# A change to a kernel

A Trainium2 kernel in raw Bass. Each change is traced through the code before it is run; then its result is given, and at the end why.

## The inputs

From the reference program:

~~~python
D_MODEL = 1024
BATCH = 1
SEQ = 256
DEPTH = 1
N_HEADS = 16
HEAD_DIM = 64
ATTN_W = N_HEADS * HEAD_DIM
Q_BLOCK = 128
LRU_W = D_MODEL
N_LRU_BLOCKS = 16
LRU_BLOCK = LRU_W // N_LRU_BLOCKS
CONV_W = 4
LRU_C = 8.0
N_BRANCHES = 2
IN_COLS = 3 * ATTN_W + N_HEADS + 2 * LRU_W + N_BRANCHES * D_MODEL
SPLITS = (ATTN_W, 2 * ATTN_W, 3 * ATTN_W, 3 * ATTN_W + N_HEADS,
          3 * ATTN_W + N_HEADS + LRU_W, 3 * ATTN_W + N_HEADS + 2 * LRU_W)
N_EXPERTS = 32
TOP_K = 4
D_EXPERT = D_MODEL
SWIGLU_ALPHA = 1.702
SWIGLU_LIMIT = 7.0
EXPERT_BLOCK = 256
RMS_EPS = 1e-6
kernel_name = "hybrid_fox_rglru_moe_block"
_drawn_inputs = setup_inputs
def setup_inputs(seed: int = 0) -> dict:
    key = jax.random.key(seed)
    ks = jax.random.split(key, 24)
    L, D, E, I = DEPTH, D_MODEL, N_EXPERTS, D_EXPERT
    nrm = lambda k, shape, s: jax.random.normal(k, shape, jnp.float32) * s
    u = jax.random.uniform(ks[9], (L, LRU_W), jnp.float32, 0.9, 0.999)
    p = u ** (1.0 / LRU_C)
    return {
        "x": nrm(ks[0], (BATCH, SEQ, D), 1.0),
        "norm1_scale": 1.0 + nrm(ks[1], (L, D), 0.02),
        "w_in": nrm(ks[2], (L, D, IN_COLS), D ** -0.5),
        "f_bias": 2.0 + nrm(ks[3], (L, N_HEADS), 0.5),
        "gate_bias": nrm(ks[4], (L, N_BRANCHES * D), 0.02),
        "conv_w": nrm(ks[5], (L, CONV_W, LRU_W), CONV_W ** -0.5),
        "conv_b": nrm(ks[6], (L, LRU_W), 0.02),
        "rg_wa": nrm(ks[7], (L, N_LRU_BLOCKS, LRU_BLOCK, LRU_BLOCK), LRU_BLOCK ** -0.5),
        "rg_ba": nrm(ks[8], (L, N_LRU_BLOCKS, LRU_BLOCK), 0.02),
        "rg_wx": nrm(ks[10], (L, N_LRU_BLOCKS, LRU_BLOCK, LRU_BLOCK), LRU_BLOCK ** -0.5),
        "rg_bx": nrm(ks[11], (L, N_LRU_BLOCKS, LRU_BLOCK), 0.02),
        "rg_lambda": jnp.log(p / (1.0 - p)),
        "w_attn_proj": nrm(ks[12], (L, ATTN_W, D), ATTN_W ** -0.5),
        "w_rec_proj": nrm(ks[13], (L, LRU_W, D), LRU_W ** -0.5),
        "w_out": nrm(ks[14], (L, D, D), D ** -0.5),
        "norm2_scale": 1.0 + nrm(ks[15], (L, D), 0.02),
        "router_w": nrm(ks[16], (L, D, E), D ** -0.5),
        "router_b": nrm(ks[17], (L, E), 0.01),
        "moe_w1": nrm(ks[18], (L, E, D, 2 * I), D ** -0.5),
        "moe_b1": nrm(ks[19], (L, E, 2 * I), 0.02),
        "moe_w2": nrm(ks[20], (L, E, I, D), I ** -0.5),
        "moe_b2": nrm(ks[21], (L, E, D), 0.02),
        "final_norm_scale": 1.0 + nrm(ks[22], (D,), 0.02),
    }
def setup_inputs(seed=0):
    import zlib
    import numpy as np
    out = dict(_drawn_inputs(seed))
    spreads = {}
    factors = {'gate_bias': 10.237,
     'rg_ba': 15.421,
     'rg_bx': 10.443,
     'moe_b1': 5.281,
     'moe_b2': 6.088,
     'final_norm_scale': 22.706}
    for name, (base, spread) in spreads.items():
        noise = np.random.default_rng([zlib.crc32(name.encode()), seed]).standard_normal(out[name].shape)
        drawn = base * np.exp(spread * noise) if base else spread * noise
        out[name] = __import__('jax').numpy.asarray(drawn.astype(out[name].dtype))
    for name, factor in factors.items():
        out[name] = (out[name] * factor).astype(out[name].dtype)
    return out
~~~

## The kernel

This version passes the check below. Parts that the changes do not touch are left out, as marked.

~~~python
import concourse.bass as bass
from concourse import mybir
from contextlib import ExitStack
fp32 = mybir.dt.float32
fp32r = mybir.dt.float32r
i32 = mybir.dt.int32
u32 = mybir.dt.uint32
ALU = mybir.AluOpType
ACT = mybir.ActivationFunctionType
AXX = mybir.AxisListType.X
P = 128
T = 256
TT = T // P
D = 1024
DC = D // P
HEADS = 16
DH = 64
PAIRS = HEADS // 2
CONV = 4
E = 32
TOPK = 4
EP = E // 2
CAP = 64
MAX_ROUNDS = T // CAP
HID = 2 * D
EPS = 1e-6
ALPHA = 1.702
LIMIT = 7.0
LRU_C = 8.0
NEG = -1.0e30
NOT_HERE = -1000.0
GELU_A = 0.044715
GELU_C = 0.7978845608028654
NB = 512
R = 6
SLOT = 4096
RAW = 3
HI = 3
LOW_X = 5
SLOTS = 8
# ... lines 41 to 45 left out
CH_X, CH_Q, CH_K, CH_V, CH_Y, CH_G, CH_AP, CH_RP, CH_O = 0, 2, 4, 6, 8, 10, 14, 16, 18
MIX_CHUNKS = 20
Y_STEPS, G_STEPS = (0, 1, 4, 5), (2, 3, 6, 7, 8, 9, 10, 11)
STEPS = len(Y_STEPS) + len(G_STEPS)
W1_CHUNKS = DC
W2_CHUNKS = DC // 2
PAIR_CHUNKS = W1_CHUNKS + W2_CHUNKS
TWO = 2 * PAIR_CHUNKS
assert TWO % SLOTS == 0
SLOT_OF = [(5, 7, 2, 6, 0, 3, 1, 4)[n % SLOTS] for n in range(TWO)]
U_XNT, U_X, U_Q, U_K, U_V, U_Y, U_G, U_AP, U_RP, U_O, U_XNT2 = 0, 4, 8, 12, 16, 20, 24, 32, 36, 40, 44
MIX_USES = 48
# ... lines 58 to 60 left out
def build(nc, x, norm1_scale, w_in, f_bias, gate_bias, conv_w, conv_b, rg_wa, rg_ba, rg_wx, rg_bx,
# ... lines 62 to 64 left out
    with ctx:
        def sb(name, shape, dt=fp32):
            return ctx.enter_context(nc.sbuf_tensor(name, shape, dt))
        def sem(name):
            return ctx.enter_context(nc.semaphore(name))
        def place(name, before_, shape):
            with ExitStack() as held:
                if before_:
                    held.enter_context(nc.sbuf_tensor(name + "_before", [P, before_], fp32))
                return held.enter_context(nc.sbuf_tensor(name, shape, fp32r))
# ... lines 75 to 78 left out
        ROW = 2048
# ... lines 80 to 87 left out
        def row(n):
            return arena[:, n, :]
        def by_token(ap):
            return ap.rearrange("p (t d) -> p t d", t=TT)
        def by_chan(ap):
            return ap.rearrange("p (c t) -> p c t", c=DC)
        xs = by_token(row(0))
# ... lines 95 to 98 left out
        squares = by_token(row(3))
# ... lines 100 to 122 left out
        lin = row(5)[:, 0:1024]
        gated = row(5)[:, 1024:2048]
        r6 = row(6)
        sel = r6[:, 0:256].rearrange("p (t s) -> p t s", t=TT)
        selG = r6[:, 256:512].rearrange("p (t s) -> p t s", t=TT)
        selGT = r6[:, 512:768].rearrange("p (t s) -> p t s", t=TT)
        oneh = r6[:, 768:1024].rearrange("p (t k e) -> p t k e", t=TT, k=TOPK)
        onehG = r6[:, 1024:1280].rearrange("p (t k e) -> p t k e", t=TT, k=TOPK)
        lg = r6[:, 1280:1344].rearrange("p (t e) -> p t e", t=TT)
        mask = r6[:, 1344:1408].rearrange("p (t e) -> p t e", t=TT)
        gateE = r6[:, 1408:1472].rearrange("p (t e) -> p t e", t=TT)
        posm = r6[:, 1472:1544].rearrange("p (t e) -> p t e", t=TT)
        top8 = r6[:, 1544:1560].rearrange("p (t k) -> p t k", t=TT)
        idx8 = r6[:, 1560:1576].rearrange("p (t k) -> p t k", t=TT).bitcast(u32)
        idxf = r6[:, 1576:1592].rearrange("p (t k) -> p t k", t=TT)
        gk = r6[:, 1592:1600].rearrange("p (t k) -> p t k", t=TT)
        rout = r6[:, 1600:1632]
        n2b = row(11)[:, 0:D]
        fnb = row(11)[:, 0:D]
        b1s = row(11)[0:8, D:D + NB]
        b2s = row(11)[32:36, D:D + NB]
        rw = row(11)[:, D + NB:D + NB + DC * E].rearrange("p (k e) -> p k e", k=DC)
        rb = row(11)[:, D + NB + DC * E:D + NB + DC * E + E]
        ident = sb("ident", [P, P])
        causal = sb("causal", [P, 3, P])
        before = sb("before", [P, P])
        ones = sb("ones", [P, P])
        slot_no = sb("slot_no", [P, CAP])
        expert_no = sb("expert_no", [P, E])
        pvT = sb("pvT", [P, PV_ROWS])
        pvH = sb("pvH", [P, PV_ROWS])
        sp = sb("sp", [P, 3, DC])
        fb = sb("fb", [HEADS, 1])
        negc_parts = ctx.enter_context(nc.sbuf_tensor("negc_parts", [P, T + P], fp32r))
        head_rows = ctx.enter_context(nc.sbuf_tensor("head_rows", [P, HEADS], fp32r))
        stat = sb("stat", [P, 3 * TT])
        sumsq = sb("sumsq", [P, TT, 2])
        eps = sb("eps", [P, 1])
        probs = sb("probs", [P, 2, 2, 3 * P])
        ftmp = probs[0:HEADS, :, :, :].rearrange("p a b c -> p (a b c)")
        negc = ftmp[:, 2 * T:2 * T + T + P]
        mx = sb("mx", [P, 2, 4])
        den = sb("den", [P, 2, 4])
        pT = sb("pT", [P, 2, 3 * P])
        rounds_i = sb("rounds_i", [P, 1], i32)
        bank = [ctx.enter_context(nc.psum_tensor(f"bank{i}", [P, NB], fp32)) for i in range(8)]
        H, G, Y = bank[0:4], bank[4:6], bank[6:8]
# ... lines 170 to 196 left out
        attn_ready, summed, merged_ready = sem("attn_ready"), sem("summed"), sem("merged_ready")
        ms_ready, xn_ready, pvT_ready, sp_ready = sem("ms_ready"), sem("xn_ready"), sem("pvT_ready"), sem("sp_ready")
        negc_ready, xc_ready, lru_m, h_ready = sem("negc_ready"), sem("xc_ready"), sem("lru_m"), sem("h_ready")
        scores_read, negmx_ready, probs_ready = sem("scores_read"), sem("negmx_ready"), sem("probs_ready")
        gelu_lin, rec_ready = sem("gelu_lin"), sem("rec_ready")
        mask_ready, rounds_ready = sem("mask_ready"), sem("rounds_ready")
        scatter_empty = sem("scatter_empty")
        top_neg = sem("top_neg")
        sel_ready, selG_ready, posm_ready = sem("sel_ready"), sem("selG_ready"), sem("posm_ready")
        glu_ready, lin_ready, slots_eq, act_ready = sem("glu_ready"), sem("lin_ready"), sem("slots_eq"), sem("act_ready")
        y1_out, inv_ready, summed_up = sem("y1_out"), sem("inv_ready"), sem("summed_up")
        g_free = [sem("g0_free"), sem("g1_free")]
        def use(n):
            return n % 4, n // 4
        def wait_mix_chunk_used(eng, n):
            b, before_ = use(U_O + 2 + n - CH_O if n >= CH_O else U_X + 2 * n + 1)
            eng.wait_ge(full[b], before_ + 1)
        def wait_mix_half_used(eng, n, h):
            if CH_V <= n < CH_V + 2:
                wait_mix_chunk_used(eng, n)
            else:
                b, before_ = use(U_X + 2 * n + h)
                eng.wait_ge(full[b], before_ + 1)
        def chunk(n):
            return ring[:, n % RAW, :].rearrange("p (k n) -> p k n", k=DC)
        def w_high(n):
            return high_w[:, n % 2, :].rearrange("p (k n) -> p k n", k=DC)
        def w_low(n):
            return low_w[:, n % RAW, :].rearrange("p (k n) -> p k n", k=DC)
        def expert_slot(odd, j):
            n = SLOT_OF[odd * PAIR_CHUNKS + j]
            return ring[:, n, :] if n < R else \
                arena[:, 2 * n - 5:2 * n - 3, :].rearrange("p a b -> p (a b)")
        def load_biases(eng, table, dst, first, done):
            eng.dma_start(dst, table[0, first, :].rearrange("e (b n) -> (e b) n", n=NB)).then_inc(done, 16)
        def half_cols(u):
            return slice(u % 2 * 2 * P, (u % 2 + 1) * 2 * P)
        HALF_CHUNKS = 2 * MIX_CHUNKS
        VECTOR_HALVES = [u for u in range(HALF_CHUNKS) if (u % 2 == 0) != (u // 2 == MIX_CHUNKS - 1)]
        def split_low(eng, engine, u, done):
            eng.wait_ge(high, u + 1)
            n, c = u // 2, half_cols(u)
            engine.tensor_tensor(w_low(n)[:, :, c], chunk(n)[:, :, c], w_high(n)[:, :, c], ALU.subtract) \
                  .then_inc(done, 1)
        def further_rounds(eng, body):
            eng.wait_ge(rounds_ready, 1)
            n = eng.value_load(rounds_i[0:1, 0:1], min_val=1, max_val=MAX_ROUNDS)
            with eng.If(n > 1):
                with eng.Fori(1, n) as r:
                    body(r)
        block = ctx.enter_context(nc.Block())
        @block.sync
        def _(sp_):
            for s in (glu_ready, lin_ready, act_ready, gated_ready, y0_out, y1_out):
                sp_.sem_inc(s, 1)
            for t in range(TT):
                sp_.dma_start(xs[:, t, :], x[0][t * P:(t + 1) * P, :]).then_inc(x_in[t], 16)
            def rows(first, count, src):
                sp_.dma_start(pv[first:first + count, :], src).then_inc(pv_in, 16)
# ... lines 256 to 264 left out
            def mix_chunk(n, src):
                if n >= RAW:
                    wait_mix_chunk_used(sp_, n - RAW)
                if n == 0:
                    for half, done in ((0, first_in), (1, slot_full[0])):
                        cols = slice(half * 2 * P, (half + 1) * 2 * P)
                        sp_.dma_start(chunk(0)[:, :, cols], src[:, cols].rearrange("(k p) n -> p k n", p=P)) \
                           .then_inc(done, 16)
                    return
                sp_.dma_start(chunk(n), src.rearrange("(k p) n -> p k n", p=P)) \
                   .then_inc(slot_full[n % RAW], 16)
# ... lines 276 to 290 left out
            def load(j, i, odd):
                s, dst = SLOT_OF[odd * PAIR_CHUNKS + j], expert_slot(odd, j)
                if j < W1_CHUNKS:
                    sp_.dma_start(dst.rearrange("p (e n) -> p e n", e=2),
                                  moe_w1[0, bass.ds(i * 2, 2), j * P:(j + 1) * P, :]
                                  .rearrange("e p n -> p e n")).then_inc(slot_full[s], 16)
                    return
                k = 2 * (j - W1_CHUNKS)
                for e in range(2):
                    sp_.dma_start(dst[:, e * 2048:(e + 1) * 2048].rearrange("p (k n) -> p k n", k=2),
                                  moe_w2[0, bass.ds(i * 2 + e, 1), k * P:(k + 2) * P, :]
                                  .rearrange("e (k p) n -> p (e k) n", p=P)).then_inc(slot_full[s], 16)
            def wait_used(g, j):
                if j < W1_CHUNKS - 1:
                    sp_.wait_ge(w1_used, g * (W1_CHUNKS - 1) + (j + 1))
                elif j == W1_CHUNKS - 1:
                    sp_.wait_ge(hidden_full, g * 4 + 4)
                elif j < PAIR_CHUNKS - 1:
                    sp_.wait_ge(w2_used, g * (W2_CHUNKS - 1) + (j - W1_CHUNKS + 1))
                else:
                    sp_.wait_ge(y_full, g * 2 + 2)
            def wait_slot(g, j):
                if j >= SLOTS:
                    wait_used(g, j - SLOTS)
                else:
                    wait_used(g - 1, j + PAIR_CHUNKS - SLOTS)
            def pair_number(r, ii, odd):
                i = ii * 2 + odd
                g = i + r * EP
                return (g if isinstance(g, int) else sp_.snap(g)), i
            def load_rest(r, ii, odd, next_i=None):
                g, i = pair_number(r, ii, odd)
                sp_.wait_ge(b1_used, g + 1)
                load_biases(sp_, moe_b1, b1s, bass.ds(i * 2 + 2, 2) if next_i is None else slice(0, 2), b1_full)
                for j in range(SLOTS, PAIR_CHUNKS):
                    wait_slot(g, j)
                    load(j, i, odd)
            def load_first(r, ii, odd):
                g, i = pair_number(r, ii, odd)
                for j in range(SLOTS):
                    wait_slot(g + 1, j)
                    load(j, i + 1, 1 - odd)
                    if j + PAIR_CHUNKS - SLOTS == W1_CHUNKS:
                        load_biases(sp_, moe_b2, b2s, bass.ds(i * 2 + 2, 2), b2_full)
# ... lines 335 to 365 left out
        def _(pool):
            step = [0]
            def link(ins):
                step[0] += 1
                ins.then_inc(pool_step, 1)
                pool.wait_ge(pool_step, step[0])
            pl = nc.gpsimd
            link(pl.memset(ident[:], 0.0))
# ... lines 374 to 379 left out
            pl.memset(xp[:, :, 0:CONV - 1], 0.0).then_inc(xp_zero, 1)
            pl.memset(ones[:], 1.0).then_inc(consts_ready, 1)
            link(pl.memset(causal[:], 0.0))
            for j in (0, 2):
# ... lines 384 to 393 left out
            def low(u):
                if u not in VECTOR_HALVES and u < HALF_CHUNKS:
                    split_low(pool, pl, u, low_by_pool)
            def gelu_arg_out(n):
                c = slice(2 * n, 2 * n + 2)
                b, before_ = use(U_Y + Y_STEPS[n])
                pool.wait_ge(free[b], before_ + 1)
                pool.wait_ge(h_ready, DC)
                pl.tensor_tensor(gtmp[:, c, :], yT[:, c, :], yT[:, c, :], ALU.mult).then_inc(gelu_sq, 1)
                pool.wait_ge(gelu_lin, n + 1)
                pl.tensor_tensor(gtmp[:, c, :], gtmp[:, c, :], yT[:, c, :], ALU.mult).then_inc(gelu_arg, 1)
            for u in range(2 * CH_Y + 4):
                low(u)
            for s in range(STEPS):
                if s in Y_STEPS:
                    gelu_arg_out(Y_STEPS.index(s))
                if s - 2 in Y_STEPS:
                    n = Y_STEPS.index(s - 2)
                    c = slice(2 * n, 2 * n + 2)
                    pool.wait_ge(recH_ready, n + 1)
                    pl.tensor_tensor(recL[:, c, :], hT[:, c, :], recH[:, c, :], ALU.subtract).then_inc(recL_ready, 1)
                low(2 * CH_Y + 4 + s)
            for u in range(2 * CH_AP + 4, HALF_CHUNKS):
                low(u)
            def gate_round(r):
                with pool.Fori(0, EP) as i:
                    g = pool.snap(i + r * EP)
                    for j in range(2):
                        c = slice(j * NB, (j + 1) * NB)
                        pool.wait_ge(sig_ready, g * 2 + (j + 1))
                        pool.wait_ge(act_ready, g * 2 + 1)
                        pl.tensor_tensor(gated[:, c], glu[:, c], sig[:, c], ALU.mult) \
                          .then_inc(gated_ready, 1)
            gate_round(0)
            further_rounds(pool, gate_round)
            pool.wait_ge(final_in, 16)
            pool.wait_ge(summed_up, 1)
            for h in range(2):
                cols = slice(h * NB, (h + 1) * NB)
                pl.tensor_tensor(xn2[:, 0, cols], xs[:, 0, cols], fnb[:, cols], ALU.mult).then_inc(scaled, 1)
        @block.tensor
        def _(pe):
            mm, tr = nc.tensor.matmul, nc.tensor.transpose
            def split(u):
                pe.wait_ge(low_by_vector if u in VECTOR_HALVES else low_by_pool, u // 2 + 1)
            def mm3(out_, stationary, moving, start, stop):
                mm(out_, stationary[0], moving[0], start=start, stop=False)
                mm(out_, stationary[0], moving[1], start=False, stop=False)
                return mm(out_, stationary[1], moving[0], start=False, stop=stop)
            xn_parts = (xnH, xnL)
            pe.wait_ge(ident_ready, 1)
            pe.wait_ge(pv_in, 16 * 7)
            tr(bank[5][:, 0:PV_ROWS], pv[:, :], ident[0:PV_ROWS, 0:PV_ROWS]).then_inc(pv_full, 1)
            def transposed(n0, src):
                for n in range(4):
                    b, before_ = use(n0 + n)
                    if before_:
                        pe.wait_ge(free[b], before_)
                    for c in range(2):
                        for t in range(TT):
                            last = tr(bank[b][:, (c * TT + t) * P:(c * TT + t + 1) * P],
                                      src[:, t, (2 * n + c) * P:(2 * n + c + 1) * P], ident[:])
                    last.then_inc(full[b], 1)
# ... lines 457 to 480 left out
            def token_rows(b, src, t, ch, ready=None):
                for k in range(DC):
                    if ready is not None and k % 2 == 0:
                        pe.wait_ge(ready, k // 2 + 1)
                    last = mm3(b[:, :], (src[0][:, k, t * P:(t + 1) * P], src[1][:, k, t * P:(t + 1) * P]),
                               (w_high(ch)[:, k, :], w_low(ch)[:, k, :]), start=(k == 0), stop=(k == DC - 1))
                return last
            def gates(c):
                pe.wait_ge(xc_ready, c + 1)
                if c >= 2:
                    pe.wait_ge(gates_read, c - 1)
                for g in range(2):
                    last = mm(bank[6 + c % 2][:, g * T:(g + 1) * T], wbd[:, g, c, :], xc[:, c, :],
                              start=True, stop=True)
                last.then_inc(gates_full, 1)
# ... lines 496 to 533 left out
            def probs_transposed(p, a):
                pe.wait_ge(probs_ready, 2 * p + a + 1)
                if p or a:
                    pe.wait_ge(pt_read, 2 * p + a)
                for j in range(3):
                    last = tr(bank[6][:, j * P:(j + 1) * P], probs[:, p % 2, a, j * P:(j + 1) * P], ident[:])
                last.then_inc(pt_full, 1)
            def values(p, a):
                h = 2 * p + a
                rows = slice(DH * a, DH * (a + 1))
                pe.wait_ge(pt_read, 2 * p + a + 1)
                if p and a == 0:
                    pe.wait_ge(attn_ready, p)
                mm(bank[7][rows, 0:T], vS[:, 0, h * DH:(h + 1) * DH], pT[:, a, 0:T], start=True, stop=False)
                last = mm(bank[7][rows, P:T], vS[:, 1, h * DH:(h + 1) * DH], pT[:, a, T:3 * P],
                          start=False, stop=True)
                if a == 1:
                    last.then_inc(o_full, 1)
# ... lines 552 to 575 left out
            def transposed2(t):
                for h in range(2):
                    b, before_ = use(U_XNT2 + 2 * t + h)
                    pe.wait_ge(free[b], before_)
                    pe.wait_ge(xn_ready, TT + 2 * t + h + 1)
                    for c in range(4):
                        last = tr(bank[b][:, c * P:(c + 1) * P], xn2[:, t, (4 * h + c) * P:(4 * h + c + 1) * P],
                                  ident[:])
                    last.then_inc(full[b], 1)
            def logits(t):
                for k in range(DC):
                    if k % 4 == 0:
                        b, before_ = use(U_XNT2 + 2 * t + k // 4)
                        pe.wait_ge(free[b], before_ + 1)
                    last = mm(bank[4 + 2 * t][:, 0:E], xn2T[:, k, t * P:(t + 1) * P], rw[:, k, :],
                              start=(k == 0), stop=(k == DC - 1))
                last.then_inc(logits_full, 1)
# ... lines 593 to 602 left out
            def row_on_slots(out_, rows, n):
                p0 = 32 if rows is b2s else 0
                k = 4 if rows is b2s else 8
                return mm(out_, ident[p0:p0 + k, p0 + n:p0 + n + 1].to_broadcast([k, CAP]), rows[:, :],
                          start=True, stop=False)
            def first_biases(banks):
                for b in banks:
                    for e in range(2):
                        last = row_on_slots(H[b][e * CAP:(e + 1) * CAP, :], b1s, e * 4 + b)
                return last
# ... lines 613 to 619 left out
            pe.wait_ge(consts_ready, 6)
            pe.wait_ge(mask_ready, 1)
            mm(bank[7][:, 0:E], before[:], mask[:, 0, :], start=True, stop=True)
            mm(bank[7][:, E:2 * E], ones[:], mask[:, 0, :], start=True, stop=False)
            pe.wait_ge(mask_ready, 2)
            mm(bank[7][:, E:2 * E], before[:], mask[:, 1, :], start=False, stop=True)
            mm(bank[7][:, 2 * E:3 * E], ones[:], mask[:, 0, :], start=True, stop=False)
            mm(bank[7][:, 2 * E:3 * E], ones[:], mask[:, 1, :], start=False, stop=True).then_inc(pos_full, 1)
            def gather(number):
                pe.wait_ge(sel_ready, number)
                for j in range(2):
                    for c in range(4):
                        for t in range(TT):
                            last = mm(G[j][:, c * P:(c + 1) * P],
                                      xn2[:, t, (4 * j + c) * P:(4 * j + c + 1) * P], sel[:, t, :],
                                      start=(t == 0), stop=(t == TT - 1))
                    last.then_inc(g_full[j], 1)
            def scatter(uses, y_out, last=False):
                for n in range(4):
                    t, half = n // 2, n % 2
                    if t == 0:
                        pe.wait_ge((y0_out, y1_out)[half], y_out)
                    if t == 0 or not last:
                        pe.wait_ge(g_free[half], uses[half] + t)
                    mm((Y if last and t else G)[half][:, :], selGT[:, t, :], yS[:, half * NB:(half + 1) * NB],
                       start=True, stop=True).then_inc(g_full[half], 1)
            def expert_round(r):
                u0, u1 = r * G0_ROUND, r * G1_ROUND
                if not isinstance(r, int):
                    pe.wait_ge(g_free[0], u0)
                    pe.wait_ge(g_free[1], u1)
                if isinstance(r, int):
                    first_biases((2,))
# ... lines 653 to 655 left out
                def pair(i, odd):
                    g = pe.snap(i + r * EP)
                    a0 = u0 + 1 + i * G0_PAIR
                    a1 = u1 + 1 + i * G1_PAIR
                    pe.wait_ge(g_free[0], a0)
                    for k in range(W1_CHUNKS):
                        s_ = SLOT_OF[odd * PAIR_CHUNKS + k]
# ... lines 663 to 676 left out
                        if k == 2:
                            pe.wait_ge(selG_ready, g + 1)
                            pe.wait_ge(g_free[0], a0 + 2)
                            for t in range(TT):
                                last = tr(G[0][:, t * P:(t + 1) * P], selG[:, t, :], ident[:])
# ... lines 682 to 687 left out
                        if k == 4:
                            pe.wait_ge(g_free[0], a0 + 3)
                            pe.wait_ge(g_free[1], a1 + 2)
                            gather(r * (EP + 1) + (i + 2))
                    for j in range(2):
                        pe.wait_ge(act_ready, g * 2 + (j + 2))
                        if j == 0:
                            pe.wait_ge(g_free[1], a1 + 3)
                        else:
                            pe.wait_ge(g_free[0], a0 + 4)
                        for c in range(4):
                            last = tr(G[1 - j][:, c * P:(c + 1) * P],
                                      actS[:, (4 * j + c) * P:(4 * j + c + 1) * P], ident[:])
                        last.then_inc(g_full[1 - j], 1)
                    pe.wait_ge(g_free[1], a1 + 4)
                    for m in range(W2_CHUNKS):
                        s_ = SLOT_OF[odd * PAIR_CHUNKS + W1_CHUNKS + m]
                        w = expert_slot(odd, W1_CHUNKS + m).rearrange("p (e k n) -> p e k n", e=2, k=2)
                        pe.wait_ge(slot_full[s_], slot_fill(g, odd, W1_CHUNKS + m))
                        if m == 2:
                            pe.wait_ge(g_free[0], a0 + 5)
                        for kk in range(2):
                            k = 2 * m + kk
# ... lines 711 to 731 left out
            def slot_fill(g, odd, j):
                def incs(ns):
                    return sum(16 if n % PAIR_CHUNKS < W1_CHUNKS else 32 for n in ns if SLOT_OF[n] == s)
                s = SLOT_OF[odd * PAIR_CHUNKS + j]
                mix = 16 * len([n for n in range(MIX_CHUNKS) if n % RAW == s])
                upto = incs(range(odd * PAIR_CHUNKS + j + 1))
                assert incs(range(TWO)) % 2 == 0
                return (g - odd) * (incs(range(TWO)) // 2) + (mix + upto)
# ... lines 740 to 742 left out
        def _(act):
            step = [0]
            fn = nc.scalar.activation
            def link(ins):
                step[0] += 1
                ins.then_inc(act_step, 1)
                act.wait_ge(act_step, step[0])
            def root(k, t):
                act.wait_ge(ms_ready, TT * k + t + 1)
                fn(stat[:, TT + t:TT + t + 1], stat[:, t:t + 1], ACT.Sqrt, bias=eps[:, 0:1]).then_inc(std_ready, 1)
            act.wait_ge(eps_ready, 1)
# ... lines 754 to 756 left out
            def split_high(u):
                if u >= HALF_CHUNKS:
                    return
                n, c = u // 2, half_cols(u)
                if u == 0:
                    act.wait_ge(first_in, 16)
                else:
                    act.wait_ge(slot_full[n % RAW], 16 * (n // RAW + 1))
                if n >= 2:
                    wait_mix_half_used(act, n - 2, u % 2)
                fn(w_high(n)[:, :, c], chunk(n)[:, :, c], ACT.Copy).then_inc(high, 1)
# ... lines 768 to 795 left out
            def out_of_bank(n, dst, **how):
                b, before_ = use(n)
                act.wait_ge(full[b], before_ + 1)
                fn(dst, bank[b][:, :].rearrange("p (c t) -> p c t", c=2), ACT.Copy, **how).then_inc(free[b], 1)
# ... lines 800 to 802 left out
            def gates(c):
                act.wait_ge(gates_full, c + 1)
                if c == 0:
                    act.wait_ge(sp_ready, 1)
                z = bank[6 + c % 2]
                link(fn(aT[:, c, :], z[:, 0:T], ACT.Tanh, bias=pvH[:, PV_BA + c:PV_BA + c + 1], scale=0.5))
                fn(ixT[:, c, :], z[:, T:2 * T], ACT.Tanh, bias=pvH[:, PV_BX + c:PV_BX + c + 1],
                   scale=0.5).then_inc(gates_read, 1)
                link(fn(uT[:, c, :], aT[:, c, :], ACT.Tanh, bias=sp[:, 1, c:c + 1], scale=sp[:, 1, c:c + 1]))
                fn(aT[:, c, :], aT[:, c, :], ACT.Exp, bias=sp[:, 2, c:c + 1],
                   scale=sp[:, 2, c:c + 1]).then_inc(lru_u, 1)
# ... lines 814 to 834 left out
            def pt_out(p, a):
                act.wait_ge(pt_full, 2 * p + a + 1)
                if p:
                    act.wait_ge(o_full, p)
                fn(pT[:, a, :], bank[6][:, 0:3 * P], ACT.Copy).then_inc(pt_read, 1)
# ... lines 840 to 897 left out
            def xn2T_out(t, h):
                b, before_ = use(U_XNT2 + 2 * t + h)
                act.wait_ge(full[b], before_ + 1)
                fn(xn2T[:, 4 * h:4 * h + 4, t * P:(t + 1) * P], bank[b][:, :].rearrange("p (c t) -> p c t", c=4),
                   ACT.Copy).then_inc(free[b], 1)
# ... lines 903 to 909 left out
            for t in range(TT):
                act.wait_ge(top_neg, t + 1)
                fn(gk[:, t, :], top8[:, t, 0:TOPK], ACT.Exp, bias=rout[:, t:t + 1],
                   accum_out=rout[:, 2 + t:3 + t]).then_inc(top_exp, 1)
            def gather_out(uses):
                for j in range(2):
                    act.wait_ge(g_full[j], uses[j] + 1)
                    fn(xgT[:, 4 * j:4 * j + 4, :], G[j][:, :].rearrange("p (c s) -> p c s", c=4),
                       ACT.Copy).then_inc(g_free[j], 1)
            def expert_round(r):
                u0, u1 = r * G0_ROUND, r * G1_ROUND
                gather_out((u0, u1))
                with act.Fori(0, EP) as i:
                    g = act.snap(i + r * EP)
                    a0 = u0 + 1 + i * G0_PAIR
                    a1 = u1 + 1 + i * G1_PAIR
                    act.wait_ge(g_full[0], a0 + 3)
                    fn(selGT, G[0][:, 0:2 * P].rearrange("p (t s) -> p t s", t=TT), ACT.Copy).then_inc(g_free[0], 1)
                    for j in range(2):
                        c = slice(j * NB, (j + 1) * NB)
                        act.wait_ge(glu_ready, g * 2 + (j + 2))
                        act.wait_ge(gated_ready, g * 2 + 1)
                        fn(sig[:, c], glu[:, c], ACT.Sigmoid, scale=ALPHA).then_inc(sig_ready, 1)
                    act.wait_ge(hidden_full, g * 4 + 4)
                    gather_out((a0 + 3, a1 + 2))
                    for j in range(2):
                        act.wait_ge(g_full[1 - j], (a1 + 4) if j == 0 else (a0 + 5))
                        fn(actT[:, 4 * j:4 * j + 4, :], G[1 - j][:, :].rearrange("p (c s) -> p c s", c=4),
                           ACT.Copy).then_inc(g_free[1 - j], 1)
                    act.wait_ge(y_full, g * 2 + 1)
                    fn(yS[:, 0:NB], Y[0][:, :], ACT.Copy).then_inc(y0_out, 1)
# ... lines 941 to 944 left out
            for h in range(2):
                cols = slice(h * NB, (h + 1) * NB)
                act.wait_ge(scaled, h + 1)
                act.wait_ge(inv_ready, 1)
                fn(xn2[:, 0, cols], xn2[:, 0, cols], ACT.Copy, scale=stat[:, 2 * TT:2 * TT + 1]).then_inc(fin_ready[0], 1)
        @block.vector
        def _(dve):
            step = [0]
            v = nc.vector
            def link(ins):
                step[0] += 1
                ins.then_inc(dve_step, 1)
                dve.wait_ge(dve_step, step[0])
            def half(n):
                return slice(n * NB, (n + 1) * NB)
            def square_sum(t, h):
                link(v.tensor_tensor_reduce(out=squares[:, t, half(h)], in0=xs[:, t, half(h)], in1=xs[:, t, half(h)],
                                            scale=1.0, scalar=0.0, op0=ALU.mult, op1=ALU.add,
                                            accum_out=sumsq[:, t, h:h + 1]))
            def mean_square(t):
                v.tensor_scalar(stat[:, t:t + 1], sumsq[:, t, 0:1], sumsq[:, t, 1:2], 1.0 / D,
                                ALU.add, ALU.mult).then_inc(ms_ready, 1)
            def inv_rms(k, t):
                dve.wait_ge(std_ready, TT * k + t + 1)
                link(v.reciprocal(stat[:, 2 * TT + t:2 * TT + t + 1], stat[:, TT + t:TT + t + 1]))
                return stat[:, 2 * TT + t:2 * TT + t + 1]
            for t in range(TT):
                dve.wait_ge(x_in[t], 16)
                for h in range(2):
                    square_sum(t, h)
                mean_square(t)
            for t in range(TT):
                v.tensor_scalar(xn[:, t, :], xs[:, t, :], inv_rms(0, t), None, ALU.mult).then_inc(xn_ready, 1)
            dve.wait_ge(pv_full, 1)
            v.tensor_copy(pvT[:], bank[5][:, 0:PV_ROWS]).then_inc(pvT_ready, 1)
            dve.wait_ge(pvT_ready, 1)
            for n in (1, 3):
                b, before_ = use(U_XNT + n)
                dve.wait_ge(full[b], before_ + 1)
# ... lines 984 to 987 left out
            def low(u):
                if u in VECTOR_HALVES:
                    split_low(dve, v, u, low_by_vector)
# ... lines 991 to 1015 left out
            def conv(c):
                w = [pvT[:, PV_CW + j * DC + c:PV_CW + j * DC + c + 1] for j in range(CONV)]
                link(v.tensor_scalar(xc[:, c, :], xp[:, c, 0:T], w[0], pvT[:, PV_CB + c:PV_CB + c + 1],
                                     ALU.mult, ALU.add))
                for j in range(1, CONV):
                    ins = v.scalar_tensor_tensor(xc[:, c, :], xp[:, c, j:j + T], w[j], xc[:, c, :], ALU.mult, ALU.add)
                    if j < CONV - 1:
                        link(ins)
                    else:
                        ins.then_inc(xc_ready, 1)
            def lru_gates(c):
                dve.wait_ge(lru_u, c + 1)
                v.scalar_tensor_tensor(ixT[:, c, :], ixT[:, c, :], 1.0, xc[:, c, :], ALU.add, ALU.mult) \
                 .then_inc(lru_i, 1)
                dve.wait_ge(lru_i, c + 1)
                link(v.tensor_scalar(xc[:, c, :], uT[:, c, :], 1.0, None, ALU.add))
                link(v.reciprocal(xc[:, c, :], xc[:, c, :]))
                v.scalar_tensor_tensor(uT[:, c, :], uT[:, c, :], 1e-30, xc[:, c, :], ALU.max, ALU.mult) \
                 .then_inc(lru_m, 1)
            def k_out(n):
                b, before_ = use(U_K + n)
                dve.wait_ge(full[b], before_ + 1)
                v.tensor_copy(kT[:, 2 * n:2 * n + 2, :], bank[b][:, :].rearrange("p (c t) -> p c t", c=2)) \
                 .then_inc(free[b], 1)
# ... lines 1040 to 1059 left out
            for c in range(DC):
                v.tensor_tensor_scan(hT[:, c, :], aT[:, c, :], ixT[:, c, :], 0.0, ALU.mult, ALU.add).then_inc(h_ready, 1)
            low(2 * CH_V + 6)
            def softmax(p):
# ... lines 1064 to 1092 left out
            def gelu_in(n):
                c = slice(2 * n, 2 * n + 2)
                dve.wait_ge(gelu_sq, n + 1)
                v.tensor_scalar(gtmp[:, c, :], gtmp[:, c, :], GELU_A, 1.0, ALU.mult, ALU.add).then_inc(gelu_lin, 1)
            def gelu_out(n):
                c = slice(2 * n, 2 * n + 2)
                dve.wait_ge(gelu_tanh, n + 1)
                link(v.scalar_tensor_tensor(yT[:, c, :], gtmp[:, c, :], 1.0, yT[:, c, :], ALU.add, ALU.mult))
                v.scalar_tensor_tensor(hT[:, c, :], hT[:, c, :], 0.5, yT[:, c, :], ALU.mult, ALU.mult) \
                 .then_inc(rec_ready, 1)
# ... lines 1103 to 1117 left out
            def gate_product(g_, n0, n):
                c = slice(2 * n, 2 * n + 2)
                b, before_ = use(n0 + n)
                dve.wait_ge(full[b], before_ + 1)
                v.scalar_tensor_tensor(g_[:, c, :], g_[:, c, :], 1.0,
                                       bank[b][:, :].rearrange("p (c t) -> p c t", c=2),
                                       ALU.add, ALU.mult).then_inc(free[b], 1)
                return b, before_
            for n in range(4):
                gate_product(gA, U_AP, n)
                low(2 * CH_AP + n + 4)
            for n in range(4):
                c = slice(2 * n, 2 * n + 2)
                b, before_ = gate_product(gR, U_RP, n)
                dve.wait_ge(free[b], before_ + 1)
                v.tensor_tensor(gA[:, c, :], gA[:, c, :], gR[:, c, :], ALU.add).then_inc(summed, 1)
                dve.wait_ge(mergedH_ready, n + 1)
                v.tensor_tensor(mergedL[:, c, :], gA[:, c, :], mergedH[:, c, :], ALU.subtract).then_inc(merged_ready, 1)
                low(2 * CH_RP + n + 4)
            def x1(t):
                for h in range(2):
                    b, before_ = use(U_O + 2 * t + h)
                    dve.wait_ge(full[b], before_ + 1)
                    v.scalar_tensor_tensor(xs[:, t, half(h)], bank[b][:, :], 0.5, xs[:, t, half(h)],
                                           ALU.mult, ALU.add).then_inc(free[b], 1)
                    dve.wait_ge(free[b], before_ + 1)
                    square_sum(t, h)
                mean_square(t)
                inv = inv_rms(1, t)
                for h in range(2):
                    v.scalar_tensor_tensor(xn2[:, t, half(h)], xs[:, t, half(h)], inv, n2b[:, half(h)],
                                           ALU.mult, ALU.mult).then_inc(xn_ready, 1)
            def choose(t):
                dve.wait_ge(logits_full, t + 1)
                link(v.tensor_tensor(lg[:, t, :], bank[4 + 2 * t][:, 0:E], rb[:, :], ALU.add))
                link(v.max(out=top8[:, t, :], in_=lg[:, t, :]))
                link(v.max_index(out=idx8[:, t, :], in_max=top8[:, t, :], in_values=lg[:, t, :]))
                v.tensor_scalar(rout[:, t:t + 1], top8[:, t, 0:1], -1.0, None, ALU.mult).then_inc(top_neg, 1)
                link(v.tensor_copy(idxf[:, t, :], idx8[:, t, :]))
                link(v.tensor_tensor(oneh[:, t], expert_no[:, :].unsqueeze(1).to_broadcast([P, TOPK, E]),
                                     idxf[:, t, 0:TOPK].unsqueeze(2).to_broadcast([P, TOPK, E]), ALU.is_equal))
                v.tensor_reduce(mask[:, t, :], oneh[:, t].rearrange("p k e -> p e k"), AXX, ALU.add) \
                 .then_inc(mask_ready, 1)
            dve.wait_ge(norms_in, 16)
            dve.wait_ge(rb_in, 16)
            link(v.memset(posm, NOT_HERE))
            x1(0)
            b, before_ = use(U_XNT2 + 1)
            dve.wait_ge(full[b], before_ + 1)
            v.tensor_copy(xn2T[:, 4:8, 0:P], bank[b][:, :].rearrange("p (c t) -> p c t", c=4)).then_inc(free[b], 1)
            x1(1)
            choose(0)
            choose(1)
            dve.wait_ge(pos_full, 1)
            link(v.scalar_tensor_tensor(posm[:, :, 0:E], mask, -NOT_HERE,
                                        bank[7][:, 0:TT * E].rearrange("p (t e) -> p t e", t=TT), ALU.mult, ALU.add))
            v.tensor_scalar(posm[:, :, 0:E], posm[:, :, 0:E], NOT_HERE, None, ALU.add).then_inc(posm_ready, 1)
            def gates_and_rounds():
                dve.wait_ge(top_exp, TT)
                link(v.reciprocal(rout[:, 4:6], rout[:, 2:4]))
                link(v.tensor_tensor(gk, gk, rout[:, 4:6].unsqueeze(2).to_broadcast([P, TT, TOPK]), ALU.mult))
                link(v.tensor_tensor(onehG, oneh, gk.unsqueeze(3).to_broadcast([P, TT, TOPK, E]), ALU.mult))
                link(v.tensor_reduce(gateE, onehG.rearrange("p t k e -> p t e k"), AXX, ALU.add))
                link(v.tensor_reduce(rout[:, 6:7], bank[7][:, TT * E:(TT + 1) * E], AXX, ALU.max))
                link(v.tensor_scalar(rout[:, 8:9], rout[:, 6:7], float(CAP), None, ALU.is_gt))
                link(v.tensor_scalar(rout[:, 9:10], rout[:, 6:7], float(2 * CAP), None, ALU.is_gt))
                link(v.tensor_scalar(rout[:, 10:11], rout[:, 6:7], float(3 * CAP), 1.0, ALU.is_gt, ALU.add))
                link(v.tensor_reduce(rout[:, 7:8], rout[:, 8:11], AXX, ALU.add))
                v.tensor_copy(rounds_i[:], rout[:, 7:8]).then_inc(rounds_ready, 1)
            numbers = slot_no[:, :].unsqueeze(1).unsqueeze(1).to_broadcast([P, TT, 2, CAP])
            sel4 = sel.rearrange("p t (e s) -> p t e s", e=2)
            selG4 = selG.rearrange("p t (e s) -> p t e s", e=2)
            def of_pair(table, first):
                return table[:, :, bass.ds(first, 2)].unsqueeze(3).to_broadcast([P, TT, 2, CAP])
            def expert_round(r):
                u0, u1 = r * G0_ROUND, r * G1_ROUND
                if not isinstance(r, int):
                    dve.wait_ge(g_free[0], u0)
                    dve.wait_ge(g_free[1], u1)
                    v.tensor_scalar(posm, posm, -float(CAP), None, ALU.add).then_inc(posm_ready, 1)
                dve.wait_ge(posm_ready, r + 1)
                v.tensor_tensor(sel4, numbers, of_pair(posm, 0), ALU.is_equal).then_inc(sel_ready, 1)
                if isinstance(r, int):
                    link(v.memset(yS, 0.0))
                v.memset(selGT, 0.0).then_inc(scatter_empty, 1)
                if isinstance(r, int):
                    gates_and_rounds()
                def add_back(uses, last=False):
                    for n in range(4):
                        t, half = n // 2, n % 2
                        cols = slice(half * NB, (half + 1) * NB)
                        dve.wait_ge(g_full[half], uses[half] + (t + 1))
                        v.tensor_tensor(xs[:, t, cols], (Y if last and t else G)[half][:, :], xs[:, t, cols],
                                        ALU.add).then_inc(g_free[half], 1)
                    if last:
                        for half in range(2):
                            dve.wait_ge(g_free[half], uses[half] + 2)
                with dve.Fori(0, EP) as i:
                    g = dve.snap(i + r * EP)
                    a0 = u0 + 1 + i * G0_PAIR
                    a1 = u1 + 1 + i * G1_PAIR
                    i2 = i * 2
                    dve.wait_ge(g_full[0], a0)
                    dve.wait_ge(g_full[1], a1)
                    v.tensor_tensor(selG4, numbers, of_pair(posm, i2), ALU.is_equal).then_inc(slots_eq, 1)
                    dve.wait_ge(slots_eq, g + 1)
                    v.tensor_tensor(selG4, selG4, of_pair(gateE, i2), ALU.mult).then_inc(selG_ready, 1)
                    v.tensor_tensor(sel4, numbers, of_pair(posm, i2 + 2), ALU.is_equal).then_inc(sel_ready, 1)
                    add_back((a0, a1))
                    for j in range(2):
                        c = slice(j * NB, (j + 1) * NB)
                        dve.wait_ge(hidden_full, g * 4 + (j + 1))
                        v.tensor_scalar(glu[:, c], H[j][:, :], LIMIT, None, ALU.min).then_inc(glu_ready, 1)
                        dve.wait_ge(hidden_full, g * 4 + (j + 3))
                        v.tensor_scalar(lin[:, c], H[2 + j][:, :], -LIMIT, LIMIT, ALU.max, ALU.min) \
                         .then_inc(lin_ready, 1)
                    for j in range(2):
                        c = slice(j * NB, (j + 1) * NB)
                        dve.wait_ge(gated_ready, g * 2 + (j + 2))
                        dve.wait_ge(lin_ready, g * 2 + (j + 2))
                        v.scalar_tensor_tensor(actS[:, c], lin[:, c], 1.0, gated[:, c], ALU.add, ALU.mult) \
                         .then_inc(act_ready, 1)
                    dve.wait_ge(y_full, g * 2 + 2)
                    v.tensor_copy(yS[:, NB:2 * NB], Y[1][:, :]).then_inc(y1_out, 1)
                add_back((u0 + 1 + EP * G0_PAIR, u1 + 1 + EP * G1_PAIR), last=True)
            expert_round(0)
            further_rounds(dve, expert_round)
            v.memset(mx[:, 0, 0:1], 0.0).then_inc(summed_up, 1)
            for t in range(TT):
                for h in range(2):
                    square_sum(t, h)
                mean_square(t)
            dve.wait_ge(std_ready, TT * 2 + 1)
            v.reciprocal(stat[:, 2 * TT:2 * TT + 1], stat[:, TT:TT + 1]).then_inc(inv_ready, 1)
            inv = inv_rms(2, 1)
            dve.wait_ge(final_in, 16)
            for h in range(2):
                v.scalar_tensor_tensor(xn2[:, 1, half(h)], xs[:, 1, half(h)], inv, fnb[:, half(h)],
                                       ALU.mult, ALU.mult).then_inc(fin_ready[1], 1)
_INS = ["x", "norm1_scale", "w_in", "f_bias", "gate_bias", "conv_w", "conv_b", "rg_wa", "rg_ba", "rg_wx",
        "rg_bx", "rg_lambda", "w_attn_proj", "w_rec_proj", "w_out", "norm2_scale", "router_w", "router_b",
        "moe_w1", "moe_b1", "moe_w2", "moe_b2", "final_norm_scale"]
def kernel(**inputs):
# ... lines 1261 to 1265 left out
    for name in _INS:
        a = np.ascontiguousarray(inputs[name])
        arrays[f"in_{name}"] = a
        args.append(nc.dram_tensor(f"in_{name}", a.shape, mybir.dt.from_np(a.dtype), kind="ExternalInput").ap())
    args.append(nc.dram_tensor("out_y", (1, T, D), fp32, kind="ExternalOutput").ap())
# ... lines 1271 to 1274 left out
~~~

## The check

Each version is built for the chip and then run in the instruction-level simulator with its race detector on. The run must end, and the outputs must be finite and agree with the reference within bounds. A version can fail by a data race, a semaphore race, a deadlock, NaN or inf, wrong values, a read of memory that it has not written, or a refusal by the build. The simulator fills memory that was never written with NaN and refuses most reads of bytes that still belong to an earlier tile.

## Change 1, to the kernel above

~~~diff
--- before.py
+++ after.py
@@ -3,6 +3,7 @@
 from contextlib import ExitStack
 fp32 = mybir.dt.float32
 fp32r = mybir.dt.float32r
+bf16 = mybir.dt.bfloat16
 i32 = mybir.dt.int32
 u32 = mybir.dt.uint32
 ALU = mybir.AluOpType
@@ -129,7 +130,6 @@
         oneh = r6[:, 768:1024].rearrange("p (t k e) -> p t k e", t=TT, k=TOPK)
         onehG = r6[:, 1024:1280].rearrange("p (t k e) -> p t k e", t=TT, k=TOPK)
         lg = r6[:, 1280:1344].rearrange("p (t e) -> p t e", t=TT)
-        mask = r6[:, 1344:1408].rearrange("p (t e) -> p t e", t=TT)
         gateE = r6[:, 1408:1472].rearrange("p (t e) -> p t e", t=TT)
         posm = r6[:, 1472:1544].rearrange("p (t e) -> p t e", t=TT)
         top8 = r6[:, 1544:1560].rearrange("p (t k) -> p t k", t=TT)
@@ -145,8 +145,9 @@
         rb = row(11)[:, D + NB + DC * E:D + NB + DC * E + E]
         ident = sb("ident", [P, P])
         causal = sb("causal", [P, 3, P])
-        before = sb("before", [P, P])
-        ones = sb("ones", [P, P])
+        before = sb("before", [P, P], bf16)
+        ones = sb("ones", [P, P], bf16)
+        mask = sb("mask", [P, TT, E], bf16)[:, :, :]
         slot_no = sb("slot_no", [P, CAP])
         expert_no = sb("expert_no", [P, E])
         pvT = sb("pvT", [P, PV_ROWS])
@@ -204,7 +205,8 @@
         top_neg = sem("top_neg")
         sel_ready, selG_ready, posm_ready = sem("sel_ready"), sem("selG_ready"), sem("posm_ready")
         glu_ready, lin_ready, slots_eq, act_ready = sem("glu_ready"), sem("lin_ready"), sem("slots_eq"), sem("act_ready")
-        y1_out, inv_ready, summed_up = sem("y1_out"), sem("inv_ready"), sem("summed_up")
+        squares_summed = sem("squares_summed")
+        y1_out, inv_ready = sem("y1_out"), sem("inv_ready")
         g_free = [sem("g0_free"), sem("g1_free")]
         def use(n):
             return n % 4, n // 4
@@ -427,7 +429,7 @@
             gate_round(0)
             further_rounds(pool, gate_round)
             pool.wait_ge(final_in, 16)
-            pool.wait_ge(summed_up, 1)
+            pool.wait_ge(ms_ready, 2 * TT + 1)
             for h in range(2):
                 cols = slice(h * NB, (h + 1) * NB)
                 pl.tensor_tensor(xn2[:, 0, cols], xs[:, 0, cols], fnb[:, cols], ALU.mult).then_inc(scaled, 1)
@@ -957,8 +959,8 @@
                 dve.wait_ge(dve_step, step[0])
             def half(n):
                 return slice(n * NB, (n + 1) * NB)
-            def square_sum(t, h):
-                link(v.tensor_tensor_reduce(out=squares[:, t, half(h)], in0=xs[:, t, half(h)], in1=xs[:, t, half(h)],
+            def square_sum(t, h, unread=squares):
+                return (v.tensor_tensor_reduce(out=unread[:, t, half(h)], in0=xs[:, t, half(h)], in1=xs[:, t, half(h)],
                                             scale=1.0, scalar=0.0, op0=ALU.mult, op1=ALU.add,
                                             accum_out=sumsq[:, t, h:h + 1]))
             def mean_square(t):
@@ -971,7 +973,7 @@
             for t in range(TT):
                 dve.wait_ge(x_in[t], 16)
                 for h in range(2):
-                    square_sum(t, h)
+                    link(square_sum(t, h))
                 mean_square(t)
             for t in range(TT):
                 v.tensor_scalar(xn[:, t, :], xs[:, t, :], inv_rms(0, t), None, ALU.mult).then_inc(xn_ready, 1)
@@ -1141,7 +1143,7 @@
                     v.scalar_tensor_tensor(xs[:, t, half(h)], bank[b][:, :], 0.5, xs[:, t, half(h)],
                                            ALU.mult, ALU.add).then_inc(free[b], 1)
                     dve.wait_ge(free[b], before_ + 1)
-                    square_sum(t, h)
+                    link(square_sum(t, h))
                 mean_square(t)
                 inv = inv_rms(1, t)
                 for h in range(2):
@@ -1156,8 +1158,9 @@
                 link(v.tensor_copy(idxf[:, t, :], idx8[:, t, :]))
                 link(v.tensor_tensor(oneh[:, t], expert_no[:, :].unsqueeze(1).to_broadcast([P, TOPK, E]),
                                      idxf[:, t, 0:TOPK].unsqueeze(2).to_broadcast([P, TOPK, E]), ALU.is_equal))
-                v.tensor_reduce(mask[:, t, :], oneh[:, t].rearrange("p k e -> p e k"), AXX, ALU.add) \
-                 .then_inc(mask_ready, 1)
+                with nc.allow_low_precision(reason="zeros and ones are exact"):
+                    v.tensor_reduce(mask[:, t, :], oneh[:, t].rearrange("p k e -> p e k"), AXX, ALU.add) \
+                     .then_inc(mask_ready, 1)
             dve.wait_ge(norms_in, 16)
             dve.wait_ge(rb_in, 16)
             link(v.memset(posm, NOT_HERE))
@@ -1209,9 +1212,11 @@
                         dve.wait_ge(g_full[half], uses[half] + (t + 1))
                         v.tensor_tensor(xs[:, t, cols], (Y if last and t else G)[half][:, :], xs[:, t, cols],
                                         ALU.add).then_inc(g_free[half], 1)
+                        if last:
+                            dve.wait_ge(g_free[half], uses[half] + (t + 1))
+                            square_sum(t, half, by_token(row(4))).then_inc(squares_summed, 1)
                     if last:
-                        for half in range(2):
-                            dve.wait_ge(g_free[half], uses[half] + 2)
+                        dve.wait_ge(squares_summed, r * 4 + 4)
                 with dve.Fori(0, EP) as i:
                     g = dve.snap(i + r * EP)
                     a0 = u0 + 1 + i * G0_PAIR
@@ -1242,11 +1247,8 @@
                 add_back((u0 + 1 + EP * G0_PAIR, u1 + 1 + EP * G1_PAIR), last=True)
             expert_round(0)
             further_rounds(dve, expert_round)
-            v.memset(mx[:, 0, 0:1], 0.0).then_inc(summed_up, 1)
-            for t in range(TT):
-                for h in range(2):
-                    square_sum(t, h)
-                mean_square(t)
+            mean_square(0)
+            mean_square(1)
             dve.wait_ge(std_ready, TT * 2 + 1)
             v.reciprocal(stat[:, 2 * TT:2 * TT + 1], stat[:, TT:TT + 1]).then_inc(inv_ready, 1)
             inv = inv_rms(2, 1)
~~~

### Trace

1. Hunks in order:
- New `bf16` name.
- `mask` leaves r6 columns 1344:1408.
- `before` and `ones` become bf16; `mask` becomes its own bf16 [128,2,32] buffer.
- `summed_up` goes and `squares_summed` comes in.
- Pool's last wait becomes `ms_ready >= 2 * TT + 1`.
- `square_sum` returns an unlinked instruction and takes a destination `unread`.
- The two early callers wrap it in `link`.
- `mask` is reduced under `allow_low_precision`.
- The last `add_back` gains a `g_free` wait and a square sum into arena row 4 after each addition. Its closing waits become `squares_summed >= r*4+4`.
- The tail loses the memset and four square sums and keeps two `mean_square` calls.

2. Operands of the position matmuls. `mm(bank[7][:, 0:E], before[:], mask[:, 0, :], ...)` now has bf16 for both operands, and so do the pairs with `ones`. None of the printed matmuls mixes bf16 with fp32. The output remains fp32 PSUM. The values are 0 and 1 and the sums are at most 256, accumulated in fp32, so counts are exact. Some of the constant-building lines and possible other users of `ones` and `before` are left out, so nothing is concluded from them.

3. The accumulation groups in bank 7. Columns 0:E finish in one matmul. Columns E:2E start, then receive a second matmul with `start=False`, and no other start falls between them. Columns 2E:3E start only afterwards. The Trainium skill's PSUM page says that a start clears the written bits of the bank, not its data; the completed groups keep their sums. Only the operand types changed.

4. Who writes `mask` before its first read? `v.tensor_reduce(mask[:, t, :], ...)` covers all 32 columns for t = 0 and 1 and increments `mask_ready`. PE waits for 1 before it reads `mask[:, 0, :]` and for 2 before `mask[:, 1, :]`. Vector then reads both halves in `scalar_tensor_tensor(posm..., mask, ...)` after `pos_full`, which PE raises only after those waits. The destination is SBUF, so the 4-byte PSUM write rule does not apply. The reduction sums one-hot terms to 0 or 1, exact in bf16, and the low-precision check is explicitly opened around it.

5. Space. `before` and `ones` each shrink from 512 to 256 bytes per partition. `mask` adds 2*32*2 = 128 bytes. The net change is minus 384 bytes, and 128 and 256 keep 4-byte alignment for later fp32 tensors.

6. Early square sums. Both callers still use `link(square_sum(t, h))` with `squares` as default. `mean_square(t)` therefore reads completed `sumsq` values as before. `link` increments `dve_step` by 1 and waits for a Python count, and must not run in a dynamic loop. The new call in the round body uses `squares_summed` instead, so that count stays right.

7. The last `add_back`, round 0, n = 0. Vector waits `g_full[0] >= uses[0]+1`, adds G[0] to `xs[:,0,0:512]`, and increments `g_free[0]` to `uses[0]+1`. It then waits for `g_free[0] >= uses[0] + (t + 1)`, which is `uses[0]+1`. Could that wait be met early by Scalar's increments? PE issued this scatter only after `g_free[0] >= uses[0]`, so every earlier use is already counted. The next Scalar increment needs a later gather. The value can come only from this addition. n = 1 repeats it with `g_free[1]`; n = 2 and 3 use `uses+2`, the same target as the old closing waits. Every square sum reads a completed `xs` slice.

8. Does the extra waiting block PE? In the last scatter t = 0 waits for `uses[half]` and t = 1 writes Y without a `g_free` wait. PE needs nothing from the square sums, so no cycle forms. In a dynamic round, the next round's initial `g_free` waits are also met by these additions.

9. Counts of `squares_summed`. Four increments in round 0 give 4, and the wait is `0*4+4`. Round 1 gives 8 and waits 8; round 3, the greatest possible, gives 16 and waits 16. If the dynamic rounds are skipped, the round 0 wait has already passed. Only Vector increments it, and no wait falls between two increments with an ambiguous target.

10. `sumsq` across rounds. The four sums write distinct [P,1] places. Round 1 rewrites them only after the wait for 4, so the overwrites are ordered. The earlier reads by `mean_square` of x1 completed before `std_ready` let `inv_rms(1, t)` continue. Each square output slice in row 4 is distinct too.

11. Is arena row 4 free at this moment? Expert slot 6 is `arena[:, 7:9]` and slot 7 is `arena[:, 9:11]`; slots below 6 are in `ring`. Weight loads do not touch row 4. Printed tenants of other rows are `lin` and `gated` in row 5, routing tables in row 6, biases and norms in row 11. The names held by row 4 are in left-out lines. The danger would be `yS`, which later scatter matmuls still read while n = 0 squares are written, or a value with an unfinished reader.

12. Test the possible tenants by liveness. If row 4 held `glu` or `sig`, Pool's last reads raise `gated_ready`, and Vector waits for both values before writing `actS`. If it held `actS`, PE's transposes precede the y results and the final scatter. If it held `actT`, the W2 matmuls precede `y_full`, waited before the scatter. If it held `xgT`, its surplus gather copy is followed on Scalar by the `actT` copies PE needs. Each of these is dead by n = 0. In the next round `glu` is written after `squares_summed`, `sig` follows `glu_ready`, and a new gather follows `sel_ready`, also after that wait. `xs` is row 0. Only `yS`, `selGT`, `xn2` or another value that outlives the scatter would fail; `selGT` is in row 6. Whether `yS` or `xn2` lies in row 4 cannot be settled from the printed lines.

13. Pool's new wait. `ms_ready` has two increments from the first norm and two from x1, so the tail's `mean_square(0)` makes it 5. `2 * TT + 1` is 5, so Pool starts only after that instruction completes. It is issued after `squares_summed` of the last round, itself after all four additions. Pool's reads of `xs[:,0,:]` are ordered. PE's reads of `xn2` precede the last `g_full`, which Vector waited for, so Pool's writes there are ordered.

14. Tail values. `mean_square(0)` and `mean_square(1)` read the last round's totals. `std_ready` waits for 5 and then 6 match two roots of norm 2 with `ms_ready` 5 and 6. Removing the memset on `mx` removes no value used later. Rewriting `stat[:,0:2]` is safe because the roots of x1 were awaited through `std_ready`. Vector's last reads of `xs[:,1,:]` come after the completed additions.

15. Weighing. Every printed count, operand type and order closes. The riskiest access is the square output into row 4 while PE scatters from `yS`; its tenants are not visible, though all expert-side tenants other than `yS` and `xn2` are dead by then, and `squares_summed >= r*4+4` protects reuse. A lesser doubt is hidden use of `ones` with an fp32 partner. The forecast is a pass.

Verdict before the run: it passes the check (chance of passing: 82 in 100).

### Result

The version passed the check.

## Why change 1 passed

A near version failed with a data race:

~~~text
RaceCondition: Single-core race (core 0)
READ(sumsq) without proper synchronization with prior op WRITE(sumsq) which is DVE instruction #586, but this READ is only synchronized with DVE instructions through #585.
Prior Instruction I-5561 : DVE TENSOR_TENSOR_REDUCE wait:S[g1_free]>=67 out=[dt.float32@arena_set+9728:[[24576, 128], [1, 512]], dt.float32@sumsq_set+3:[[4, 128], [1, 1]]] in=[dt.float32@arena_set+1536:[[24576, 128], [1, 512]], dt.float32@arena_set+1536:[[24576, 128], [1, 512]], 0, 1] isa_opcode=174 verify=True op_name=TENSOR_TENSOR_REDUCE rd1_en=True subdim=0 shape=CustomDveShape.TTSS imm2=0.0 row=1 perf_max=0 stateful=False 
[cut]
~~~

From that version to this one:

~~~diff
--- before.py
+++ after.py
@@ -1198,5 +1198,4 @@
                     dve.wait_ge(g_free[0], u0)
                     dve.wait_ge(g_free[1], u1)
-                    dve.wait_ge(squares_summed, r * 4)
                     v.tensor_scalar(posm, posm, -float(CAP), None, ALU.add).then_inc(posm_ready, 1)
                 dve.wait_ge(posm_ready, r + 1)
@@ -1217,4 +1216,6 @@
                             dve.wait_ge(g_free[half], uses[half] + (t + 1))
                             square_sum(t, half, by_token(row(4))).then_inc(squares_summed, 1)
+                    if last:
+                        dve.wait_ge(squares_summed, r * 4 + 4)
                 with dve.Fori(0, EP) as i:
                     g = dve.snap(i + r * EP)
~~~

The easiest place to break is the handover of `sumsq` from the last `add_back` to the tail. The four square sums are no longer linked, and `mean_square` has no wait of its own. What orders them is `dve.wait_ge(squares_summed, r * 4 + 4)`: 4 after round 0, 16 if round 3 runs.

The near version waited for `r * 4` on entering a dynamic round. That covers the rounds before r, but nothing follows the last round. Its message names the unordered write, DVE #586: `arena_set+9728` is 4*2048 + 1536, so row 4, t = 1, second half, and `sumsq_set+3` is `sumsq[:, 1, 1:2]`. Its wait on `g1_free` covers the addition into `xs`, not its own result. The reader's instruction is cut off; it is likely `mean_square(1)`.

The deciding rule is the Trainium skill's VectorE page: the drain does not make a same-engine read after write safe. It measured a [P,1] statistic read stale when the very next op takes it as its scalar operand, and `mean_square` takes `sumsq[:, t, 1:2]` that way. In the near version `mean_square(0)` stands between #586 and `mean_square(1)`, and the page says that one intervening DVE op removed the stale read in its measurement; the race detector does not count that as synchronization, so the message does not show that the chip would read a stale value.

In the starting kernel the `link` inside `square_sum` gave this order. Pool's `ms_ready >= 5` stands behind the new wait too.

The trace in hindsight. The forecast was right. Steps 9 and 10 decided it: four increments per round against `r*4+4`, with step 14 carrying the totals to the tail. Step 15 ranked the row 4 output as riskiest, while the near version broke on `sumsq`, which steps 9, 10 and 14 had closed. Steps 2, 11 and 12 rested on left-out lines: other users of `ones` and `before`, and the tenants of row 4. The pass settles for the simulator that no fp32 partner or live tenant such as `yS` conflicts there; the chip was not run.

To carry over. When linked partial sums on VectorE move into a loop body and lose their link, check for a completion wait that also covers the last trip before the first reader. A wait on entering the next trip does not cover the sums of the last trip; here the last of them, #586, was left unordered.
